# A change to a kernel

A Trainium2 kernel in raw Bass. Each change is traced through the code before it is run; then its result is given, and at the end why.

## The inputs

From the reference program:

~~~python
D_MODEL = 1024
BATCH = 1
SEQ = 512
DEPTH = 2
N_A_LAYERS = DEPTH // 2
N_B_LAYERS = DEPTH - N_A_LAYERS
A_HEADS = 16
A_HEAD_DIM = D_MODEL // A_HEADS
A_QKV_WIDTH = 3 * A_HEADS * A_HEAD_DIM
Q_BLOCK = 128
B_GROUPS = ((128, 1), (512, 4), (2048, 16))
B_N_GROUPS = len(B_GROUPS)
B_HEADS_PER_GROUP = 8
B_HEAD_DIM = 64
B_WINDOW_STEPS = 128
B_Q_WIDTH = B_N_GROUPS * B_HEADS_PER_GROUP * B_HEAD_DIM
B_OUT_WIDTH = B_HEADS_PER_GROUP * B_HEAD_DIM
B_KV_WIDTH = 2 * B_Q_WIDTH
ALIBI_TOTAL_HEADS = B_N_GROUPS * B_HEADS_PER_GROUP
D_FF = 2816
CONV_WIDTH = 3
RMS_EPS = 1e-6
CHUNK = 64
N_EVEN = (DEPTH + 1) // 2
N_ODD = DEPTH // 2
EPS = 1e-6
ROPE_THETA = 10000.0
GM_GROUPS = 4
GM_GROUP_DIM = 128
GM_WIDTH = GM_GROUPS * GM_GROUP_DIM
GM_BLOCK = 128
MLA_HEADS = 8
MLA_Q_RANK = 384
MLA_KV_RANK = 256
MLA_NOPE = 64
MLA_ROPE = 32
MLA_V = 64
MLA_QK = MLA_NOPE + MLA_ROPE
ATTN_BLOCK = 128
EVEN_IN = 2 * GM_WIDTH + MLA_Q_RANK + MLA_KV_RANK + MLA_ROPE
RET_HEADS = 4
def setup_inputs(seed=0):
    out = dict(first_inputs(seed))
    for name, value in second_inputs(seed + 1).items():
        if name != "x":
            out[name + "_2"] = value
    return out
def setup_inputs(seed=0):
    import zlib
    import numpy as np
    out = dict(_drawn_inputs(seed))
    spreads = {}
    factors = {'mla_q_a_norm_2': 4.993,
     'mla_kv_a_norm_2': 3.434,
     'mla_q_norm_2': 4.904,
     'mla_k_norm_2': 5.011,
     'gm_v_norm_2': 3.221,
     'gm_b_s_2': 2.843,
     'ret_out_norm_2': 3.09}
    for name, (base, spread) in spreads.items():
        noise = np.random.default_rng([zlib.crc32(name.encode()), seed]).standard_normal(out[name].shape)
        drawn = base * np.exp(spread * noise) if base else spread * noise
        out[name] = __import__('jax').numpy.asarray(drawn.astype(out[name].dtype))
    for name, factor in factors.items():
        out[name] = (out[name] * factor).astype(out[name].dtype)
    return out
~~~

## The kernel

This version passes the check below. Parts that the changes do not touch are left out, as marked.

~~~python
from contextlib import ExitStack
import numpy as np
import concourse.bass as bass
from concourse import mybir
F32 = mybir.dt.float32
F32R = mybir.dt.float32r
BF16 = mybir.dt.bfloat16
U16 = mybir.dt.uint16
ALU = mybir.AluOpType
ACT = mybir.ActivationFunctionType
AX = mybir.AxisListType.X
S = 512
# ... lines 13 to 18 left out
NSQ = 2
# ... lines 20 to 32 left out
    def __init__(self, key, matrix, K, groups, k0=0):
        self.key, self.matrix, self.K, self.k0 = key, matrix, K, k0
# ... lines 35 to 51 left out
def stages():
    out = []
    def add(*a):
# ... lines 55 to 86 left out
    def __init__(self, sem, step=1):
        self.sem, self.step, self.n, self.value, self.known = sem, step, 0, {}, False
# ... lines 89 to 100 left out
class Queue:
    def __init__(self, e):
        self.e, self.met = e, {}
    def wait_ge(self, sem, value):
        if value > self.met.get(id(sem), 0):
            self.met[id(sem)] = value
            self.e.wait_ge(sem, value)
# ... lines 108 to 112 left out
class Tiles:
    def __init__(self, nc):
        self.nc = nc
    def sb(self, scope, name, shape, dt=F32):
        return scope.enter_context(self.nc.sbuf_tensor("m_" + name, shape, dt))
# ... lines 118 to 121 left out
        self.n, self.par, self.h, self.segs = n, par, h, segs
        self.width = sum(s["n"] for s in segs)
class Unit:
    def __init__(self, n, p, part, parts, jobs, g=0):
        self.n, self.p, self.part, self.jobs, self.g = n, p, part, jobs, g
        self.first, self.final = part == 0, part == parts - 1
def causal_units(pairs):
    units, nj = [], 0
    for p in range(pairs):
        for part, qbs in enumerate([(0, 1), (2,), (3,)]):
            jobs = []
            for par in range(2):
# ... lines 134 to 138 left out
                jobs.append(Job(nj, par, 2 * p + par, segs))
                nj += 1
            units.append(Unit(len(units), p, part, 3, jobs))
    return units
# ... lines 143 to 149 stand in the diff
                for par in range(2):
                    segs, c0 = [], 0
                    for b in blks:
                        lo = max(0, b - 1) if g == 0 else b
# ... lines 154 to 156 left out
                    jobs.append(Job(nj, par, 2 * p + par, segs))
                    nj += 1
                units.append(Unit(len(units), p, part, len(lots), jobs, g))
# ... lines 160 to 171 left out
def build(nc, a):
    ST, NCH = stages()
    ctx = ExitStack()
    with ctx:
        tl = Tiles(nc)
        sb, ring = tl.sb, tl.ring
        def sem(name, step=1):
            s = Signal(ctx.enter_context(nc.semaphore(name)), step)
            signals.append(s)
            return s
        signals = []
        ps = [ctx.enter_context(nc.psum_tensor(f"ps{i}", [128, 512], F32)) for i in range(8)]
# ... lines 184 to 188 left out
        ident = sb(ctx, "ident", [128, 128])
        identb = sb(ctx, "identb", [128, 128], BF16)
# ... lines 191 to 193 left out
        diag = sb(ctx, "diag", [128, S])
        sqs = ring(ctx, "sq", NSQ, [128, S])
# ... lines 196 to 220 left out
        with ExitStack() as c:
            B_q = sb(c, "B_q", [128, 12, S])
# ... lines 223 to 225 left out
            B_top = sb(c, "B_top", [128, 4, 3, 8])
            B_rcr = sb(c, "B_rcr", [128, 16])
            with ExitStack() as c2:
                B_k = sb(c2, "B_k", [128, 12, S])
                B_bias = sb(c2, "B_bias", [128, 2, 512])
                B_P = ring(c2, "B_P", 6, [128, S])
# ... lines 232 to 239 stand in the diff
            E_k = sb(c, "E_k", [128, 8, S])
            E_v = sb(c, "E_v", [128, 4, 512])
            E_r3 = sb(c, "E_r3", [128, S], BF16)
            E_sel = sb(c, "E_sel", [128, 16, 128], BF16)
# ... lines 244 to 276 left out
        A_units, B_units, E_units = causal_units(8), dilated_units(), causal_units(4)
# ... lines 278 to 289 left out
        def bank(*key):
            return ps[bank_of.get(key, 0)]
        d_cf, d_id, d_idb, d_mk = (sem(f"d_{n}", 16) for n in ("cf", "id", "idb", "mk"))
# ... lines 293 to 305 stand in the diff
        s_lo, s_xlo, s_x, s_col, s_diag = (sem(f"s_{n}") for n in ("lo", "xlo", "x", "col", "diag"))
        s_ev, s_step, s_tap, s_gated, s_alo, s_olo, s_ones, s_acc = (
            sem(f"s_{n}") for n in ("ev", "step", "tap", "gated", "alo", "olo", "ones", "acc"))
        s_top, s_inv, s_prob, s_vpt, s_bout = (sem(f"s_{n}") for n in ("top", "inv", "prob", "vpt", "bout"))
        s_psq, s_zero, s_rot, s_hsum, s_kpe = (sem(f"s_{n}") for n in ("psq", "zero", "rot", "hsum", "kpe"))
        def tensor_program(e):
            q = Queue(e)
            free = [(s_ones.sem, 0)] * 8
            taken = {}
            def take(kind, *key):
                ids = dict(main=(0, 1, 2, 3, 4, 5), side=(6, 7), turn=(4, 5), score=(0, 1, 2, 3), out=(6, 7),
                           osc=(0, 1), opv=(2, 3, 4, 5))[kind]
                n = taken[kind] = taken.get(kind, -1) + 1
                bank_of[key] = b = ids[n % len(ids)]
                return b
# ... lines 321 to 327 left out
            def project(s, half, ready, evacuated, hooks={}):
                at = s.first
                for g in s.groups:
                    own = {m: take("main", s.key, m) for m in g}
                    for k in range(s.K):
                        for m in g:
                            w, o = weights(at // CT), at % CT * 128
                            q.wait_ge(*ready(k))
                            if k == 0:
                                q.wait_ge(*free[own[m]])
                            i = mm3(ps[own[m]][:, :], w[:, 0, o:o + 128], w[:, 1, o:o + 128], half(k, 0), half(k, 1),
                                    k == 0, k == s.K - 1)
                            ends = [("chunk", at // CT)] if at % CT == CT - 1 else []
                            if k == s.K - 1:
                                ends.append((s.key, m))
                                free[own[m]] = evacuated(m)
                            if g is s.groups[-1] and m == g[-1]:
                                ends.append((s.key, "k", k))
                            if ends:
                                i.then_inc(*s_mm(*ends))
                            at += 1
                            for hook in hooks.get(at - s.first, ()):
                                hook()
# ... lines 351 to 394 left out
            def xhalf(k, i):
# ... lines 396 to 400 left out
            def attention(pre, units, spec):
# ... lines 402 to 425 left out
                def turn(u):
                    for j in u.jobs:
                        b = take("turn", pre, "turn", j.n)
                        q.wait_ge(*(s_exp if pre == "B" else s_prob)[pre, j.n])
                        q.wait_ge(*free[b])
                        for o in range(0, j.width, 128):
                            i = e.transpose(ps[b][:, o:o + 128], P[j.n % 6][:, o:o + 128], ident[:, :])
                        i.then_inc(*s_turn((pre, j.n)))
                        free[b] = copied(j)[pre, j.n]
                def weighted(u):
# ... lines 436 to 439 left out
                    if u.first:
                        q.wait_ge(*free[b])
                    q.wait_ge(*spec["vready"])
                    lists = [[(j, s["c0"] + 128 * i, kb, s, i == 0, i == len(s["kbs"]) - 1) for s in j.segs
                              for i, kb in enumerate(s["kbs"])] for j in u.jobs]
                    for n in range(max(len(l) for l in lists)):
                        for l in lists:
                            if n < len(l):
                                j, c0, kb, s, first, final = l[n]
                                q.wait_ge(*copied(j)[pre, j.n])
                                i = e.matmul(ps[b][64 * j.par:64 * j.par + 64, spec["to"](u, s)],
                                             spec["v"](u, j, kb), PT[j.n % 4][:, c0:c0 + 128], start=first, stop=final)
                    i.then_inc(*s_pv((pre, u.n)))
                    if u.final:
# ... lines 454 to 466 stand in the diff
            def in_order(u, s):
                return slice(s["oc"], s["oc"] + 128)
            q.wait_ge(*s_ones["ones"])
            project(ST["ain"], xhalf, lambda k: s_xlo["mix0", k],
                    lambda m: s_step["forget", 0] if m == 24 else s_ev["ain", m],
                    {24: [xstat("mix0")], 32: [row("mix0")]})
            project_rows(ST["av"], xhalf, lambda k: s_xlo["mix0", k], lambda ci, tb: s_aev["av", ci, tb])
# ... lines 474 to 496 left out
            q.wait_ge(*free[b])
            q.wait_ge(*s_rowc["mix1"])
            for n in range(4):
                i = e.matmul(ps[b][:, n:n + 1], rb("mix1")[0:1, n:S:4], ones[0:1, 0:1], start=True, stop=True)
            i.then_inc(*s_tok("tok"))
            free[b] = s_aev["tok"]
            project_rows(ST["bv"], xhalf, lambda k: s_xlo["kvn", k], lambda ci, tb: s_aev["bv", ci, tb],
                         lambda ci: ci > 0)
            def B_tile(u):
                return 4 * u.g + u.p
            def B_tokens(u, s):
                return slice(s["oc"], s["oc"] + 128) if u.g == 0 else slice(s["qb"], S, 4)
# ... lines 509 to 515 stand in the diff
                                    ident[:, :])
                i.then_inc(*s_stats(p))
                free[b] = s_soft["rows", p]
            def B_back(p, kind):
                b = take(kind, "back", p)
                q.wait_ge(*free[b])
                q.wait_ge(*s_soft["rows", p])
                for n in range(4):
# ... lines 524 to 558 stand in the diff
                q=lambda u, j, s: B_q[64 * j.par:64 * j.par + 64, B_tile(u), 128 * s["qb"]:128 * s["qb"] + 128],
                k=lambda u, j, s: B_k[64 * j.par:64 * j.par + 64, B_tile(u), 128 * s["kbs"][0]:128 * s["kbs"][-1] + 128],
# ... lines 561 to 570 stand in the diff
            project(ST["ei"], xhalf, lambda k: s_xlo["fm", k], lambda m: s_ev["ei", m], hooks)
            project_rows(ST["eg"], xhalf, lambda k: s_xlo["fm", k], lambda ci, tb: s_aev["eg", ci, tb])
            b = take("side", "sums")
            counted = {"n": 0}
            def sums(tile, h, squared):
                def hook():
                    n = counted["n"]
                    counted["n"] += 1
                    b = bank_of["sums",]
                    if n == 0:
                        q.wait_ge(*free[b])
# ... lines 582 to 584 left out
                    e.matmul(ps[b][0:16, :], E_oneh[0:96, h, :], tile[0:96, :], start=n == 0, stop=n == 15,
                             skip_group_check=True).then_inc(*s_sums(h))
# ... lines 587 to 596 left out
            for g in range(4):
                b = take("main", "gate", g)
                q.wait_ge(*free[b])
                q.wait_ge(*s_zero["wt"])
# ... lines 601 to 604 left out
                i.then_inc(*s_gate(g))
# ... lines 606 to 608 left out
            def E_scale(h):
                for name in ("q", "k"):
                    b = take("turn", "scale", name, h)
                    q.wait_ge(*free[b])
# ... lines 613 to 678 left out
        def vector_program(e):
# ... lines 680 to 743 left out
            def out_projection(s, nm, gain, before):
                half = len(s.chunks) // 2
# ... lines 746 to 761 left out
            def attention(pre, units, spec):
# ... lines 763 to 768 left out
                def tops(u):
                    for j in u.jobs:
# ... lines 771 to 776 left out
                        for si, s in enumerate(j.segs):
                            sc = bank(pre, "score", j.n)[:, s["c0"]:s["c0"] + s["n"]]
                            if pre == "B":
                                q.wait_ge(*spec["biased"](u))
                                i = e.tensor_tensor_reduce(
                                    out=P[j.n % 6][:, s["c0"]:s["c0"] + s["n"]], in0=sc, in1=spec["bias"](u, j, s),
                                    scale=-1.0, scalar=3.0e38, op0=ALU.add, op1=ALU.min, accum_out=mx[:, si:si + 1])
                            else:
                                i = e.reduce_max(mx[:, si:si + 1], sc, AX, negate=True)
                        i.then_inc(*s_top((pre, j.n)))
                def turned(u):
                    j = u.jobs[1]
                    q.wait_ge(*s_turn[pre, j.n])
                    if j.n >= 4:
                        q.wait_ge(*s_pv[pre, (j.n - 4) // 2])
                    e.tensor_copy(spec["PT"][j.n % 4][:, 0:j.width],
                                  bank(pre, "turn", j.n)[:, 0:j.width]).then_inc(*s_vpt((pre, j.n)))
                def normalized(u):
                    for j in u.jobs:
                        ns = len(j.segs)
                        q.wait_ge(*s_exp[pre, j.n])
                        e.reciprocal(stt[j.n % 6][:, 12:12 + ns], columns(j)[0]).then_inc(*s_inv((pre, j.n)))
                    for j in u.jobs:
                        ns, p, st = len(j.segs), P[j.n % 6], stt[j.n % 6]
                        q.wait_ge(*s_inv[pre, j.n])
                        if ns == 4:
                            pv = p[:, :].rearrange("p (s n) -> p s n", s=4)
                            i = e.tensor_tensor(
                                pv, pv, st[:, 12:16].rearrange("p (s o) -> p s o", o=1).broadcast_to([128, 4, 128]), ALU.mult)
                        else:
                            for si, s in enumerate(j.segs):
                                c = slice(s["c0"], s["c0"] + s["n"])
                                i = e.tensor_scalar(p[:, c], p[:, c], st[:, 12 + si:13 + si], None, ALU.mult)
# ... lines 810 to 822 stand in the diff
            def nothing(u):
                pass
            def out_split(pre):
                def out(u):
                    p = u.p if pre == "A" else 4 + u.p
                    q.wait_ge(*s_ohi[pre, u.p])
                    e.tensor_tensor(xs[:, p, 1, :], bank(pre, "out", u.n)[:, :], xs[:, p, 0, :].bitcast(F32),
                                    ALU.subtract).then_inc(*s_olo((pre, u.p)))
# ... lines 831 to 842 left out
            for k in range(1, 8):
# ... lines 844 to 846 left out
                e.tensor_tensor(qsum[:, :], qsum[:, :], first_squares[k - 1][:, :], ALU.add).then_inc(*s_acc(("mix0", k)))
            factors("mix0", rc("mix0"))
            def forget(g):
                z, s1, s2, s3 = A_cw
                q.wait_ge(*s_mm["ain", 24])
                q.wait_ge(*s_rowc["mix0"])
                e.tensor_tensor(z[:, :], bank("ain", 24)[0:16, :], rb("mix0")[0:16, :], ALU.mult).then_inc(*s_step(("forget", 0)))
                q.wait_ge(*s_step["forget", 0])
                e.tensor_scalar(z[:, :], z[:, :], col("bf", 0, 0, 16), None, ALU.add).then_inc(*s_step(("forget", 1)))
            def forget_sum():
# ... lines 857 to 860 left out
                q.wait_ge(*s_soft["forget"])
                done(e.tensor_scalar(z[:, :], z[:, :], 0.0, None, ALU.min), 2)
                done(e.tensor_tensor(z[:, :], s1[:, :], z[:, :], ALU.subtract), 3)
                q.wait_ge(*s_zero["A"])
# ... lines 865 to 963 left out
            def bq(g):
                for m in g:
                    q.wait_ge(*s_mm["bq", m])
# ... lines 967 to 972 left out
            def bk(g):
                for m in g:
                    q.wait_ge(*s_mm["bk", m])
# ... lines 976 to 986 left out
            def chained(p, n, i):
                i.then_inc(*s_step(("lse", p, n)))
                q.wait_ge(*s_step["lse", p, n])
            def B_below(p):
                h = slice(2 * p, 2 * p + 2)
                top = B_top[:, :, 0, h]
                q.wait_ge(*s_soft["nat", p])
                chained(p, "top", e.tensor_reduce(top, B_nat[:, :, :, 1, h].rearrange("p n g h -> p n h g"), AX, ALU.min))
                e.tensor_tensor(B_share[:, :, :, h], B_nat[:, :, :, 1, h],
                                B_top[:, :, 0:1, h].broadcast_to([128, 4, 3, 2]),
                                ALU.subtract).then_inc(*s_step(("lse", p, "below")))
# ... lines 998 to 1016 stand in the diff
                q.wait_ge(*(s_bout if g else s_ohi)["B", 4 * g + p])
                e.tensor_tensor(o, o, bank("spread", p, g)[:, :], ALU.mult).then_inc(*s_step(("spread", p, g)))
                if g:
                    q.wait_ge(*s_step["spread", p, g])
                    if g == 2:
                        q.wait_ge(*s_step["mix", p, 1])
                    e.tensor_tensor(B_q[:, p, :], B_q[:, p, :], o, ALU.add).then_inc(*s_step(("mix", p, g)))
            def B_split(p):
                q.wait_ge(*s_xhi["bmix", p])
                e.tensor_tensor(xs[:, p, 1, :], B_q[:, p, :], xs[:, p, 0, :].bitcast(F32),
                                ALU.subtract).then_inc(*s_xlo(("bmix", p)))
            def B_out(u):
                t = 4 * u.g + u.p
                if u.g:
                    q.wait_ge(*s_pv["B", u.n])
# ... lines 1032 to 1048 stand in the diff
                    return B_bias[:, j.par, 256 - s["n"]:256]
                return B_bias[:, j.par, 128 + 128 * u.g:256 + 128 * u.g]
# ... lines 1051 to 1058 stand in the diff
            out_projection(ST["bout"], "ffn1", "ffn1", lambda m: s_x["f0.dn1", m])
            ffn_conv(1, "f1", "ffn1", "bout", "fm", "fm")
            def column(n, i):
                i.then_inc(*s_col(("both", n)))
                q.wait_ge(*s_col["both", n])
            def two_norms():
# ... lines 1065 to 1068 left out
                e.tensor_tensor(r2[:, 4:8], r2[:, 0:4], bank("stat", "m2_0")[:, 0:4], ALU.mult).then_inc(*s_col(("both", 1)))
# ... lines 1070 to 1073 left out
            def x_final(k):
                q.wait_ge(*s_rowc["fm"])
                q.wait_ge(*s_sq["m2_0", k])
                e.scalar_tensor_tensor(out=x[:, k, :], in0=x[:, k, :], scalar=col("fin", k), in1=rb("fm")[:, :],
                                       op0=ALU.mult, op1=ALU.mult).then_inc(*s_x(("fin", k)))
# ... lines 1079 to 1087 left out
            def scaled(m, t):
                q.wait_ge(*s_mm["ei", m])
                q.wait_ge(*s_rowc["m2_0"])
                return e.tensor_tensor(t[:, :], bank("ei", m)[:, :], R[:, :], ALU.mult)
            def ei(g):
                for m in g:
                    if m < 5:
                        t = E_t[m % 2]
                        if m >= 2:
                            q.wait_ge(*s_xlo["cs", m - 2])
# ... lines 1098 to 1100 left out
                        e.scalar_tensor_tensor(out=E_cs[:, m, 1, :], in0=t[:, :],
                                               scalar=col("qa", m) if m < 3 else col("kva", m - 3),
                                               in1=E_cs[:, m, 0, :].bitcast(F32), op0=ALU.mult,
                                               op1=ALU.subtract).then_inc(*s_xlo(("cs", m)))
# ... lines 1105 to 1174 left out
            def piece(i, n):
                i.then_inc(*s_step(("pieces", n)))
                q.wait_ge(*s_step["pieces", n])
# ... lines 1178 to 1213 left out
                    e.scalar_tensor_tensor(out=t[0:96, h, :], in0=bank("scale", name, h)[0:96, :],
                                           scalar=col("gq1" if name == "q" else "gk1", 0, 0, 96), in1=t[0:96, h, :],
                                           op0=ALU.mult, op1=ALU.mult).then_inc(*s_step(("scale", name, h)))
# ... lines 1217 to 1288 left out
        def scalar_program(e):
# ... lines 1290 to 1358 left out
            def out_projection(s, nm):
                half = len(s.chunks) // 2
# ... lines 1361 to 1371 left out
            def attention(pre, units, spec):
                P, PT, stt = spec["P"], spec["PT"], spec["st"]
                def exps(u):
                    for j in u.jobs:
                        ns, p, st = len(j.segs), P[j.n % 6], stt[j.n % 6]
                        total, top = spec["keep"](j) if pre == "B" else (st[:, 8:8 + ns], st[:, 4:4 + ns])
                        q.wait_ge(*s_top[pre, j.n])
# ... lines 1379 to 1381 left out
                        for si, s in enumerate(j.segs):
                            c = slice(s["c0"], s["c0"] + s["n"])
                            i = e.activation(p[:, c], of[:, c], ACT.Exp, bias=top[:, si:si + 1],
                                             scale=-1.0 if pre == "B" else 1.0, accum_out=total[:, si:si + 1])
                        i.then_inc(*s_exp((pre, j.n)))
                def turned(u):
                    for j in u.jobs[:1] if pre == "B" else u.jobs:
                        q.wait_ge(*s_turn[pre, j.n])
                        if j.n >= 4:
                            q.wait_ge(*s_pv[pre, (j.n - 4) // 2])
                        e.activation(PT[j.n % 4][:, 0:j.width], bank(pre, "turn", j.n)[:, 0:j.width],
# ... lines 1393 to 1405 stand in the diff
                    p = u.p if pre == "A" else 4 + u.p
                    e.activation(xs[:, p, 0, :], bank(pre, "out", u.n)[:, :], ACT.Copy).then_inc(*s_ohi((pre, u.p)))
                return out
# ... lines 1409 to 1415 left out
            def ain(g):
                if g[0] == 24:
                    z, s1, s2, s3 = A_cw
                    q.wait_ge(*s_step["forget", 1])
                    e.activation(s1[:, :], z[:, :], ACT.Abs).then_inc(*s_soft(("forget", 0)))
                    q.wait_ge(*s_soft["forget", 0])
                    e.activation(s1[:, :], s1[:, :], ACT.Exp, scale=-1.0).then_inc(*s_soft(("forget", 1)))
                    q.wait_ge(*s_soft["forget", 1])
                    q.wait_ge(*s_ones["ones"])
                    e.activation(s1[:, :], s1[:, :], ACT.Ln, bias=ones[0:16, 0:1]).then_inc(*s_soft("forget"))
            def rows_out(s, dest, scale, ready):
                def evacuate(g):
                    ci = s.groups.index(g)
                    for tb in range(4):
                        q.wait_ge(*s_mm[s.key, ci, tb])
                        q.wait_ge(*ready(ci))
                        e.activation(dest[:, tb, 512 * ci:512 * ci + 512], bank(s.key, ci, tb)[:, :], ACT.Copy,
                                     scale=scale(ci)[:, tb:tb + 1]).then_inc(*s_aev((s.key, ci, tb)))
# ... lines 1434 to 1438 left out
            def ffn_conv(n, key, nxt, gain):
                act, us, ts, vs = F_act[n], F_u[n], F_t[n], F_v[n]
                made = []
                for h in range(2):
                    up, dn = ST[f"{key}.up{h}"], ST[f"{key}.dn{h}"]
                    def high(j, up=up, h=h):
                        q.wait_ge(*s_gated[up.key, j])
                        if h:
                            q.wait_ge(*s_mm[f"{key}.dn0", 7])
                        e.activation(act[:, j, 0, :], vs[j % 2][:, :], ACT.Copy).then_inc(*s_ahi((up.key, j)))
                    def evacuate(g, up=up, high=high):
# ... lines 1450 to 1452 left out
                        for i, m in enumerate(g):
                            q.wait_ge(*s_ev[up.key, m])
                            e.activation(ts[(2 * j + i) % 4][:, :], us[(2 * j + i) % 4][:, 2:S + 2], ACT.Identity,
                                         scale=col(f"cw{n}", 3 * m + 2), bias=col(f"cb{n}", m)).then_inc(*s_conv((up.key, m)))
# ... lines 1457 to 1465 left out
            def ffn_gated(n, key, nxt, gain):
                act, ts, vs = F_act[n], F_t[n], F_v[n]
                for h in range(2):
                    up, dn = ST[f"{key}.up{h}"], ST[f"{key}.dn{h}"]
                    def high(j, up=up, h=h):
                        q.wait_ge(*s_gated[up.key, j])
                        if h:
                            q.wait_ge(*s_mm[f"{key}.dn0", 7])
                        e.activation(act[:, j, 0, :], vs[j % 2][:, :], ACT.Copy).then_inc(*s_ahi((up.key, j)))
# ... lines 1475 to 1495 left out
            def B_rows_out(p):
                q.wait_ge(*s_stats[p])
                if p:
                    q.wait_ge(*s_back[p - 1])
                e.activation(B_rows[0:32, :], bank("stats", p)[0:32, :], ACT.Copy).then_inc(*s_soft(("rows", p)))
# ... lines 1501 to 1507 stand in the diff
            def B_shares(p):
# ... lines 1509 to 1534 stand in the diff
                    e.activation(B_q[:, u.p, :], bank("B", "out", u.n)[:, :], ACT.Copy).then_inc(*s_ohi(("B", u.p)))
            over(ST["bq"], bq)
            over(ST["bk"], nothing)
            q.wait_ge(*s_tok["tok"])
            e.activation(B_rcr[:, 0:4], bank("tok")[:, 0:4], ACT.Copy).then_inc(*s_aev("tok"))
# ... lines 1540 to 1546 stand in the diff
            hi(ST["ei"].chunks[0] + 3)
            xnorms()
            def ei(g):
                for m in g:
                    if m < 5:
# ... lines 1552 to 1554 left out
                        e.activation(E_cs[:, m, 0, :], t[:, :], ACT.Copy, scale=col(nm, k)).then_inc(*s_xhi(("cs", m)))
# ... lines 1556 to 1567 left out
                    else:
                        q.wait_ge(*s_ev["ei", m])
                        e.activation(E_u[:, m - 6, :], E_t[m % 2][:, :], ACT.Gelu_apprx_tanh).then_inc(*s_soft(("u", m - 6)))
                        if m == 6:
                            row("kva", E_rb[1])
            def eg(g):
                for tb in range(4):
                    q.wait_ge(*s_mm["eg", 0, tb])
                    q.wait_ge(*s_col["both"])
                    e.activation(E_v[:, tb, :], bank("eg", 0, tb)[:, :], ACT.Gelu_apprx_tanh,
                                 scale=rc("m2_0")[:, tb:tb + 1]).then_inc(*s_aev(("eg", 0, tb)))
            def ek(g):
# ... lines 1580 to 1582 left out
                if m >= 2:
                    q.wait_ge(*s_sums[8 + m - 2])
# ... lines 1585 to 1628 left out
            def og(n):
                s = ST[f"og{n}"]
                def evacuate(g):
# ... lines 1632 to 1643 left out
                    if n:
                        q.wait_ge(*s_mm["oo0", 7])
                    e.activation(O_go[:, k, 0, :], t[:, :], ACT.Copy).then_inc(*s_ahi((s.key, k)))
# ... lines 1647 to 1652 left out
        def gpsimd_program(e):
            q = Queue(e)
            def load(out, src, d, event):
                e.dma_start(out, src).then_inc(*d(event))
# ... lines 1657 to 1663 left out
            load(A_sel[:, :, :].bitcast(U16), a["sel"], d_sel, "sel")
            e.memset(A_c3[:, :], 0.0)
            e.memset(A_onr[:, :], 1.0).then_inc(*s_zero("A"))
            def margins(n, after):
                q.wait_ge(*after)
                for u in F_u[n]:
                    i = e.memset(u[:, 0:2], 0.0)
                i.then_inc(*s_zero(("F", n)))
            margins(0, s_mm["aout", 7])
# ... lines 1673 to 1688 stand in the diff
            load(E_sel[:, :, :].bitcast(U16), a["sel"], d_selE, "sel")
            load(E_wt[:, :, :], a["gmw"], d_gmw, "gmw")
            load(E_bB[:, :, :], a["gmb"], d_gmb, "gmb")
            load(E_oneh[:, :, :], a["oneh"], d_oneh, "oneh")
            load(E_rope[:, :], a["ropem"], d_rope, "rope")
            e.memset(E_r3[:, :], 0.0).then_inc(*s_zero("E"))
            q.wait_ge(*s_zero["E"])
            q.wait_ge(*d_gmw["gmw"])
            e.memset(E_wt[64:128, :, 0:64], 0.0).then_inc(*s_zero("wt"))
            q.wait_ge(*s_zero["wt"])
# ... lines 1699 to 1701 left out
            q.wait_ge(*s_mm["f2.dn1", 7])
# ... lines 1703 to 1713 left out
            for h in range(4):
                for n in range(4):
# ... lines 1716 to 1724 left out
                    e.tensor_tensor(sqs[0][:, :], o, o, ALU.mult).then_inc(*s_hsum((h, n, "square")))
                    q.wait_ge(*s_hsum[h, n, "square"])
                    e.tensor_tensor(t[:, :], t[:, :], sqs[0][:, :], ALU.add).then_inc(*s_hsum((h, n)))
        def sync_program(e):
            q = Queue(e)
            e.dma_start(cf[:, :], a["cf"]).then_inc(*d_cf("cf"))
            def load(c):
                if c >= NRAW:
                    q.wait_ge(*s_hi[c - NRAW])
                    q.wait_ge(*s_lo[c - NRAW])
                e.dma_start(raw[c % NRAW][:, :], a["w"][c]).then_inc(*d_w[c % NRAW](("w", c)))
# ... lines 1736 to 1741 left out
            for k in range(8):
                q.wait_ge(*s_x["f3.dn1", k])
# ... lines 1744 to 1756 left out
def host_consts():
    f = np.float32
    o = {}
    def bits(v):
        return (np.ascontiguousarray(v).view(np.uint32) >> 16).astype(np.uint16)
    o["ident"] = np.eye(128, dtype=f)
    o["identb"] = bits(np.eye(128, dtype=f))
    m = np.zeros((128, 2, 128), f)
    i = np.arange(128)
    m[:, 0, :] = np.where(i[:, None] >= i[None, :], 0.0, NEG)
    m[:, 1, :] = np.where(i[:, None] // 64 >= i[None, :] // 64, 0.0, NEG)
    o["maskb"] = bits(m)
    sel = np.zeros((128, 16, 128), f)
    for h in range(16):
# ... lines 1771 to 1783 stand in the diff
    d1 = i[:, None] - i[None, :]
    for h in range(8):
        bias[:, h, 0:256] = np.where((d0 >= 0) & (d0 <= 128), -slopes[0, h] * d0.astype(f), NEG)
# ... lines 1787 to 1789 left out
    oneh = np.zeros((128, 16, 16), f)
# ... lines 1791 to 1795 left out
        return (np.arange(S, dtype=f)[:, None] * inv[None, :]).astype(np.float64).T
# ... lines 1797 to 1897 left out
~~~

## The check

Each version is built for the chip and then run in the instruction-level simulator with its race detector on. The run must end, and the outputs must be finite and agree with the reference within bounds. A version can fail by a data race, a semaphore race, a deadlock, NaN or inf, wrong values, a read of memory that it has not written, or a refusal by the build. The simulator fills memory that was never written with NaN and refuses most reads of bytes that still belong to an earlier tile.

## Change 1, to the kernel above

~~~diff
--- before.py
+++ after.py
@@ -143,7 +143,7 @@
 def dilated_units():
     units, nj = [], 0
     for p in range(4):
-        for g in range(3):
+        for g in (1, 2, 0):
             lots = [[(0, 1), (2, 3)], [(0, 1, 2, 3)], [(0, 1, 2, 3)]][g]
             for part, blks in enumerate(lots):
                 jobs = []
@@ -232,8 +232,6 @@
                 B_PT = ring(c2, "B_PT", 4, [128, S])
                 B_st = ring(c2, "B_st", 6, [128, 16])
         B_rows = qsum
-        B_a3, B_pc = diag[:, :].bitcast(BF16)[:, 0:512], diag[:, :].bitcast(BF16)[:, 512:896].rearrange("p (n c) -> p n c", n=4)
-        B_selp = [sqs[i][:, 0:384].bitcast(BF16).rearrange("p (n s) -> p n s", n=6) for i in range(2)]
         B_share, B_rest = (sqs[i][:, 384:480].rearrange("p (n g h) -> p n g h", n=4, g=3) for i in range(2))
         with ExitStack() as c:
             E_q = sb(c, "E_q", [128, 8, S])
@@ -293,13 +291,12 @@
         d_x = [sem(f"d_x{i}", 16) for i in range(4)]
         d_w = [sem(f"d_w{i}", 16) for i in range(NRAW)]
         d_sel, d_selE = (sem(f"d_{n}", 16) for n in ("sel", "selE"))
-        d_selp = [sem(f"d_selp{i}", 16) for i in range(2)]
         d_bias = [sem(f"d_bias{g}", 16) for g in range(2)]
         d_gmw, d_gmb, d_oneh, d_rope = (sem(f"d_{n}", 16) for n in ("gmw", "gmb", "oneh", "rope"))
         d_ropeo, d_decay, d_out = (sem(f"d_{n}", 16) for n in ("ropeo", "decay", "out"))
         s_mm, s_stat, s_row, s_score, s_turn, s_pv = (sem(f"s_{n}") for n in ("mm", "stat", "row", "score", "turn", "pv"))
-        s_sums, s_gate, s_tok, s_stats, s_back, s_alpha, s_spread, s_scale = (
-            sem(f"s_{n}") for n in ("sums", "gate", "tok", "stats", "back", "alpha", "spread", "scale"))
+        s_sums, s_gate, s_tok, s_stats, s_back, s_spread, s_scale = (
+            sem(f"s_{n}") for n in ("sums", "gate", "tok", "stats", "back", "spread", "scale"))
         s_hi, s_xhi, s_sq, s_root, s_rowc = (sem(f"s_{n}") for n in ("hi", "xhi", "sq", "root", "rowc"))
         s_conv, s_silu, s_ahi, s_aev, s_soft, s_exp, s_pt, s_ohi = (
             sem(f"s_{n}") for n in ("conv", "silu", "ahi", "aev", "soft", "exp", "pt", "ohi"))
@@ -454,13 +451,15 @@
                         free[b] = spec["evacuated"](u)
                 n = len(units)
                 for i in range(n + 3):
+                    if 2 <= i <= n + 1 and pre == "B":
+                        turn(units[i - 2])
                     if i < n:
                         spec["before"](units[i])
                         scores(units[i])
-                    spec["among"](i)
                     if i >= 3:
                         weighted(units[i - 3])
-                    if 2 <= i <= n + 1:
+                    spec["among"](i)
+                    if 2 <= i <= n + 1 and pre != "B":
                         turn(units[i - 2])
             def nothing(u):
                 pass
@@ -509,7 +508,7 @@
             def B_stats(p, kind):
                 b = take(kind, "stats", p)
                 q.wait_ge(*free[b])
-                q.wait_ge(*s_exp["B", B_units[4 * p + 3].jobs[-1].n])
+                q.wait_ge(*s_exp["B", B_units[4 * p + 1].jobs[-1].n])
                 q.wait_ge(*s_zero["B"])
                 for r in range(4):
                     i = e.transpose(ps[b][0:32, r:S:4], B_stat[:, r, :, :, :].rearrange("p g w h -> p (g w h)"),
@@ -524,35 +523,27 @@
                     i = e.transpose(ps[b][:, 32 * n:32 * n + 32], B_rows[0:32, 128 * n:128 * n + 128], ident[0:32, 0:32])
                 i.then_inc(*s_back(p))
                 free[b] = s_soft["nat", p]
-            def B_alpha(p, kind):
-                b = take(kind, "alpha", p)
-                q.wait_ge(*free[b])
-                q.wait_ge(*s_step["pieces", "B", p])
-                for n in range(4):
-                    i = e.transpose(ps[b][:, 0:256].bitcast(BF16)[0:96, 128 * n:128 * n + 128], B_pc[:, n, :], identb[:, :])
-                i.then_inc(*s_alpha(p))
-                free[b] = s_soft["alpha", p]
             def B_spread(p, g, kind):
                 b = take(kind, "spread", p, g)
                 q.wait_ge(*free[b])
-                q.wait_ge(*s_soft["alpha", p])
-                q.wait_ge(*d_selp[p // 2]["selp"])
-                e.matmul(ps[b][:, :], B_selp[p // 2][0:96, 3 * (p % 2) + g, :], B_a3[0:96, :], start=True,
-                         stop=True).then_inc(*s_spread((p, g)))
+                q.wait_ge(*s_step["share", p])
+                for n in range(4):
+                    share = B_share[:, n, g, 2 * p:2 * p + 2].rearrange("p (h o) -> p h o", o=1).broadcast_to([128, 2, 64])
+                    i = e.matmul(ps[b][:, 128 * n:128 * n + 128], share, ident[:, :], start=True, stop=True)
+                i.then_inc(*s_spread((p, g)))
                 free[b] = s_step["spread", p, g]
             def B_among(i):
                 for p in range(4):
-                    n = i - 4 * p - 3
+                    n = i - 4 * p
                     if n == 2:
                         B_stats(p, "score")
                     if n == 3:
                         B_back(p, "score")
-                    if n == 5:
-                        B_alpha(p, "score")
-                    if n in (6, 7) and p < 3:
-                        B_spread(p, 0 if n == 6 else 2, "score")
-                        if n == 6:
-                            B_spread(p, 1, "score")
+                    if n == 6:
+                        B_spread(p, 0, "score")
+                        B_spread(p, 1, "score")
+                    if n == (7 if p < 3 else 6):
+                        B_spread(p, 2, "score")
             attention("B", B_units, dict(
                 P=B_P, PT=B_PT, before=nothing, among=B_among, to=B_tokens, vready=s_aev["bv", 2, 3],
                 ready=lambda u, j: [s_ev["bq", B_tile(u)], s_ev["bk", B_tile(u)]],
@@ -561,10 +552,7 @@
                 more=lambda j, s: [],
                 v=lambda u, j, kb: B_v[:, kb, 512 * u.g + 64 * j.h:512 * u.g + 64 * j.h + 64],
                 evacuated=lambda u: (s_bout if u.g else s_ohi)["B", B_tile(u)]))
-            def B_last(g):
-                return lambda: B_spread(3, g, "side")
-            project(ST["bout"], xhalf, lambda k: s_xlo["bmix", k], lambda m: s_x["bout", m],
-                    {4: [lambda: B_alpha(3, "side")], 6: [B_last(0), B_last(1)], 8: [B_last(2)]})
+            project(ST["bout"], xhalf, lambda k: s_xlo["bmix", k], lambda m: s_x["bout", m])
             ffn("f1", "ffn1", after_outproj("ffn1"))
             hooks = {8: [xstat("fm"), xstat("m2_0")], 15: [row("m2_0")], 22: [row("fm")], 31: [xstat("qa", 3)],
                      44: [row("qa")], 46: [xstat("kva", 2)], 62: [row("kva")]}
@@ -810,13 +798,13 @@
                         i.then_inc(*s_prob((pre, j.n)))
                 n = len(units)
                 for i in range(n + 3):
+                    if 2 <= i <= n + 1 and pre == "B":
+                        turned(units[i - 2])
                     if i < n:
                         spec["before"](units[i])
                         tops(units[i])
                     if 1 <= i <= n and pre != "B":
                         normalized(units[i - 1])
-                    if 2 <= i <= n + 1 and pre == "B":
-                        turned(units[i - 2])
                     spec["among"](i)
                     if i >= 3 and units[i - 3].final:
                         spec["out"](units[i - 3])
@@ -998,19 +986,12 @@
             def B_shares(p):
                 h = slice(2 * p, 2 * p + 2)
                 share, rest = B_share[:, :, :, h], B_rest[:, :, :, h]
-                def piece(n):
-                    return B_pc[:, :, 32 * n:32 * n + 24].rearrange("p n (g h) -> p n g h", g=3)[:, :, :, h]
                 q.wait_ge(*s_soft["shares", p])
                 chained(p, 0, e.tensor_tensor(rest, share, B_nat[:, :, :, 0, h], ALU.mult))
                 chained(p, 1, e.reduce_sum(B_top[:, :, 1, h], rest.rearrange("p n g h -> p n h g"), AX))
                 chained(p, 2, e.reciprocal(B_top[:, :, 2, h], B_top[:, :, 1, h]))
-                chained(p, 3, e.tensor_tensor(share, share, B_top[:, :, 2:3, h].broadcast_to([128, 4, 3, 2]), ALU.mult))
-                q.wait_ge(*s_zero["B2"])
-                chained(p, 4, e.tensor_copy(piece(0), share))
-                chained(p, 5, e.tensor_tensor(rest, share, piece(0), ALU.subtract))
-                chained(p, 6, e.tensor_copy(piece(1), rest))
-                chained(p, 7, e.tensor_tensor(rest, rest, piece(1), ALU.subtract))
-                e.tensor_copy(piece(2), rest).then_inc(*s_step(("pieces", "B", p)))
+                e.tensor_tensor(share, share, B_top[:, :, 2:3, h].broadcast_to([128, 4, 3, 2]),
+                                ALU.mult).then_inc(*s_step(("share", p)))
             def B_mix(p, g):
                 o = B_q[:, 4 * g + p, :]
                 q.wait_ge(*s_spread[p, g])
@@ -1032,17 +1013,17 @@
                     e.tensor_copy(B_q[:, t, :], bank("B", "out", u.n)[:, :]).then_inc(*s_bout(("B", t)))
             def B_among(i):
                 for p in range(4):
-                    n = i - 4 * p - 3
-                    if n == 3:
+                    n = i - 4 * p
+                    if n == 4:
                         B_below(p)
-                    if n == 4:
+                    if n == 5:
                         B_shares(p)
-                    if n == 6:
+                    if n == 7:
                         B_mix(p, 0)
                         B_mix(p, 1)
-                    if n == 7:
+                    if n == 8:
                         B_mix(p, 2)
-                    if n == 8:
+                    if n == 9:
                         B_split(p)
             def B_bias_of(u, j, s):
                 if u.g == 0:
@@ -1051,8 +1032,6 @@
             q.wait_ge(*s_zero["B"])
             attention("B", B_units, dict(P=B_P, PT=B_PT, st=B_st, before=nothing, among=B_among, keep=B_keep, bias=B_bias_of,
                                          biased=lambda u: d_bias[min(u.g, 1)]["bias", u.p], out=B_out))
-            B_split(2)
-            B_shares(3)
             for g in range(3):
                 B_mix(3, g)
             B_split(3)
@@ -1393,13 +1372,15 @@
                                      ACT.Copy).then_inc(*s_pt((pre, j.n)))
                 n = len(units)
                 for i in range(n + 3):
+                    if 2 <= i <= n + 1 and pre == "B":
+                        turned(units[i - 2])
                     if i < n:
                         exps(units[i])
                     spec["among"](i)
                     if i >= 3 and units[i - 3].final:
                         q.wait_ge(*s_pv[pre, units[i - 3].n])
                         spec["out"](units[i - 3])
-                    if 2 <= i <= n + 1:
+                    if 2 <= i <= n + 1 and pre != "B":
                         turned(units[i - 2])
             def out_split(pre):
                 def out(u):
@@ -1501,7 +1482,7 @@
             def B_nat_out(p):
                 q.wait_ge(*s_back[p])
                 if p:
-                    q.wait_ge(*s_step["pieces", "B", p - 1])
+                    q.wait_ge(*s_step["lse", p - 1, 0])
                 e.activation(B_nat[:, :, 1:3, :, :].rearrange("p n g w h -> p n (g w h)"),
                              bank("back", p)[:, 0:128].rearrange("p (n c) -> p n c", n=4),
                              ACT.Copy).then_inc(*s_soft(("nat", p)))
@@ -1509,26 +1490,19 @@
                 share = B_share[:, :, :, 2 * p:2 * p + 2]
                 q.wait_ge(*s_step["lse", p, "below"])
                 e.activation(share, share, ACT.Exp, scale=-1.0).then_inc(*s_soft(("shares", p)))
-            def B_alpha_out(p):
-                q.wait_ge(*s_alpha[p])
-                if p:
-                    q.wait_ge(*s_spread[p - 1, 2])
-                e.activation(B_a3[0:96, :], bank("alpha", p)[:, 0:256].bitcast(BF16)[0:96, :],
-                             ACT.Copy).then_inc(*s_soft(("alpha", p)))
             def B_split(p):
                 q.wait_ge(*s_step["mix", p, 2])
                 e.activation(xs[:, p, 0, :], B_q[:, p, :], ACT.Copy).then_inc(*s_xhi(("bmix", p)))
             def B_among(i):
                 for p in range(4):
-                    n = i - 4 * p - 3
+                    n = i - 4 * p
                     if n == 2:
                         B_rows_out(p)
                     if n == 3:
                         B_nat_out(p)
+                    if n == 4:
                         B_shares(p)
-                    if n == 5:
-                        B_alpha_out(p)
-                    if n == 7:
+                    if n == 8:
                         B_split(p)
             def B_out(u):
                 if u.g == 0:
@@ -1540,7 +1514,6 @@
             over(ST["bv"], rows_out(ST["bv"], B_v, lambda ci: rc("mix1") if ci == 0 else B_rcr,
                                     lambda ci: s_aev["tok"] if ci else s_col["mix1"]))
             attention("B", B_units, dict(P=B_P, PT=B_PT, st=B_st, among=B_among, keep=B_keep, out=B_out))
-            B_alpha_out(3)
             B_split(3)
             out_projection(ST["bout"], "ffn1")
             ffn_conv(1, "f1", "fm", "fm")
@@ -1673,16 +1646,10 @@
             q.wait_ge(*s_mm["f0.dn1", 7])
             e.memset(B_stat[:, :, :, :, :], 0.0).then_inc(*s_zero("B"))
             for u in B_units:
-                if u.n == 4:
-                    q.wait_ge(*s_mm["bv", 2, 3])
-                    for half in range(2):
-                        load(B_selp[half][:, :, :].bitcast(U16), a["selp"][:, 6 * half:6 * half + 6, :], d_selp[half], "selp")
-                    e.memset(B_pc[:, :, :], 0.0).then_inc(*s_zero("B2"))
-                    q.wait_ge(*s_zero["B2"])
                 if u.first and u.g < 2:
                     a0, a1 = (0, 256) if u.g == 0 else (256, 512)
                     if u.p:
-                        q.wait_ge(*s_top["B", B_units[u.n - (3 if u.g == 0 else 2)].jobs[-1].n])
+                        q.wait_ge(*s_top["B", B_units[u.n - 3].jobs[-1].n])
                     load(B_bias[:, :, a0:a1], a["biasB"][:, 2 * u.p:2 * u.p + 2, a0:a1], d_bias[u.g], ("bias", u.p))
             margins(1, s_mm["bout", 7])
             q.wait_ge(*s_mm["f1.dn1", 7])
@@ -1771,13 +1738,6 @@
         for b in (0, 32, 64):
             sel[b + h, h, :] = 1.0
     o["sel"] = bits(sel)
-    selp = np.zeros((128, 12, 128), f)
-    for p in range(4):
-        for g in range(3):
-            for b in (0, 32, 64):
-                selp[b + 8 * g + 2 * p, 3 * p + g, :64] = 1.0
-                selp[b + 8 * g + 2 * p + 1, 3 * p + g, 64:] = 1.0
-    o["selp"] = bits(selp)
     slopes = np.exp2(-8.0 * np.arange(1, 25) / 24).astype(f).reshape(3, 8)
     bias = np.full((128, 8, 512), NEG, f)
     d0 = i[:, None] + 128 - np.arange(256)[None, :]
~~~

### Trace

1. The diff in order.
- `dilated_units`: order per pair becomes g = 1, 2, 0, so units are 4p (g1), 4p+1 (g2), 4p+2 and 4p+3 (g0).
- The views `B_a3`, `B_pc`, `B_selp` and semaphores `d_selp`, `s_alpha` go.
- Tensor attention loop: for B, `turn` moves to the front of the trip; for all, `among` moves behind `weighted`.
- `B_stats` waits on the exps of unit 4p+1 instead of 4p+3.
- `B_alpha` goes; `B_spread` becomes four fp32 matmuls of a broadcast `B_share` against `ident`.
- Tensor `B_among`: stats n=2, back n=3, spreads 0 and 1 at n=6, spread 2 at n=7 (p=3: n=6), with n = i - 4p. The hooks in the `bout` projection go.
- Vector: `turned` first for B; `B_shares` ends in `("share", p)`; `B_among` has below 4, shares 5, mixes 0 and 1 at 7, mix 2 at 8, split 9; the tail loses two calls.
- Scalar: `turned` first for B; `B_nat_out` waits on `("lse", p-1, 0)`; rows 2, nat 3, shares 4, split 8; alpha goes.
- Gpsimd: the `selp` load and `B_pc` memset go; the bias wait is `u.n - 3` for both groups. Host: `selp` goes.

2. Statistics with the new order. Is waiting on unit 4p+1 enough for `B_stats`? `B_nat_out` writes `B_nat[:, :, 1:3, ...]` from 32 columns, which are 2 groups x 2 x 8 heads, so the transposes carry only g1 and g2, units 4p and 4p+1. The exps of 4p+1 follow both tops. Enough. `B_keep` is left out, but this layout leaves group 0 to be kept in `B_nat` directly.

3. Group 0 values in `B_nat`. `B_below(p)` at vector trip 4p+4 reads the tops of 4p+3, written by the vector engine at trip 4p+3. It waits on `s_soft["nat", p]`, issued on the scalar queue after `exps(4p+3)`, which waited on `s_top` for those jobs. `B_shares(p)` at trip 4p+5 reads totals; `turned(4p+3)` at the head of that trip waits on `s_turn`, whose transpose waited on `s_exp`. For p=3 that is trip 17, inside the limit `i <= n + 1`. Both reads are covered.

4. Rewriting. Does `B_nat_out(p)` overwrite values still being read? The last reader of `B_nat` for p-1 is the multiply that increments `("lse", p-1, 0)`, which is the new wait. `B_stat` is next written by `tops(4p+4)` behind a score issued after `B_stats(p)`; the Trainium skill (TensorE) states that matmuls complete in program order. Closed.

5. Bias slots. Unit 4 (g1, p=1) waits on the top of unit 1, the last g2 reader of columns 256:512. Unit 6 (g0) waits on unit 3, the last reader of 0:256. With `u.n - 3` both name the right unit.

6. New matmul. `share` is [128, 2, 64] with a zero step, fp32, and `ident` is [128, 128] fp32. Output column 128n+t of row (h, c) is the share of token t in block n for head h. The four starts in one bank write disjoint columns and none accumulates; the PSUM page of the Trainium skill says `first_mm` clears bits, not data. The values are right, and `s_step["share", p]` orders the write.

7. Turn and out banks. `turn(i-2)` needs exps of trip i-2 and copies of trip i-1; `turned(i-2)` needs `s_pv` of unit i-4, issued at trip i-1. Out banks 6 and 7 alternate over three tiles per pair; p=1 g2 at trip 8 reuses the bank of p=0 g0, which the scalar queue evacuates at trip 6. No cycle here.

8. Score banks, counted by hand. `take` with "score" rotates over four banks; a unit takes two, one per job (`bank(pre, "score", j.n)`). From a relative count of 0:
- trip 0: 0, 1; trip 1: 2, 3; trip 2: 4, 5, stats0 6; trip 3: 7, 8, back0 9; trip 4: 10, 11; trip 5: 12, 13.
- trip 6: scores 14, 15; then `B_among(6)`: p=0, n=6 gives spread(0,0) 16 and spread(0,1) 17; p=1, n=2 gives stats1 18.
- trip 7: scores 19 and 20.
Take 20, the second job of unit 7, falls on the same bank as take 16, spread(0,0), whatever the starting offset, because exactly four takes separate them.

9. Who frees that bank? `B_spread` sets `free[b] = s_step["spread", p, g]`, so the bank opens when the vector engine runs the multiply in `B_mix(0, 0)`. Vector `B_among` runs it at `n == 7`, trip 7 for p=0. The vector order in trip 7 is `turned(units[5])`, `tops(units[7])`, then `among(7)`. `tops(units[7])` must read the score of the second job, which the tensor queue cannot issue until `free[b]` is met. The body of `scores` and the wait lines of `tops` are left out; the bank protocol (`free`, `s_score`) and the reads of `sc` require both waits. If the score wait were absent, spread(0,0) would be overwritten before its reader.

10. Can either side get past? The tensor queue is in order: `turn(units[5])` passes, the first score's bank wait (take 19, bank of take 15, freed by `tops(6)`) passes, the second stalls. The vector engine stalls in `tops(units[7])`; `B_mix(0, 0)` is behind it. Neither the scalar nor the gpsimd queue increments `("spread", 0, 0)`. The loop closes.

11. Was the old timing subject to this? Old spreads 0 and 1 came at n=6 of `i - 4p - 3`, and the mixes also at n=6, in the same trip and before the next `tops`. The new mixes are one trip later than the spreads, so the slack of one trip is gone.

12. Remaining places. The p=3 spreads at trip 18 have no later scores, and the vector tail mixes them. A left-out declaration of `selp` cannot be judged. Nothing earlier than trip 7 fails.

13. Weighing. The cycle in trip 7 is fixed by queue order and the bank rotation, independent of timing, and is met before any output. The forecast is a deadlock between tensor scores of unit 7 and vector `tops(units[7])`.

Verdict before the run: it deadlocks (chance of passing: 5 in 100).

### Result

The version was refused by the build.

~~~text
AssertionError: matmul: the stationary operand (lhsT) lowers to [[512, 128], [1, 2], [0, 64]], which must be a [K, M] pattern with exactly one free dimension (got 3 dims including the partition dim); slice or rearrange lhsT so its free dims merge (the compiler back end: "RHS AP can only have one free dimension")
  line 547, in tensor_program: attention("B", B_units, dict(
  line 461, in attention: spec["among"](i)
  line 543, in B_among: B_spread(p, 0, "score")
  line 532, in B_spread: i = e.matmul(ps[b][:, 128 * n:128 * n + 128], share, ident[:, :], start=True, stop=True)
~~~

## Trying a fix

The message refuses the stationary operand of the new matmul in `B_spread`: `[[512, 128], [1, 2], [0, 64]]` is 128 partitions, two heads at step 1, and 64 copies at step 0. Those steps cannot merge, so two free dimensions remain where one is allowed. The change set this off with `broadcast_to([128, 2, 64])`. A repair has to supply one head per matmul: `[128, 1]` broadcast to `[128, 64]`, written to that head's 64 partitions, as `weighted` does. No other printed matmul carries such a broadcast.

The build stopped before the cycle of trace steps 8 to 10 could show. Take 20 waits on `("spread", 0, 0)`, which vector trip 7 gives only after `tops(units[7])`. Issuing spreads 0 and 1 at n=7 for p < 3 closes it and keeps the vector order and its tail.

~~~diff
--- before.py
+++ after.py
@@ -529,6 +529,8 @@
                 q.wait_ge(*s_step["share", p])
                 for n in range(4):
-                    share = B_share[:, n, g, 2 * p:2 * p + 2].rearrange("p (h o) -> p h o", o=1).broadcast_to([128, 2, 64])
-                    i = e.matmul(ps[b][:, 128 * n:128 * n + 128], share, ident[:, :], start=True, stop=True)
+                    for c in range(2):
+                        share = B_share[:, n, g, 2 * p + c:2 * p + c + 1].broadcast_to([128, 64])
+                        i = e.matmul(ps[b][64 * c:64 * c + 64, 128 * n:128 * n + 128], share, ident[:, :],
+                                     start=True, stop=True)
                 i.then_inc(*s_spread((p, g)))
                 free[b] = s_step["spread", p, g]
@@ -540,5 +542,5 @@
                     if n == 3:
                         B_back(p, "score")
-                    if n == 6:
+                    if n == (7 if p < 3 else 6):
                         B_spread(p, 0, "score")
                         B_spread(p, 1, "score")
~~~

Each stationary operand now has one free dimension, and the eight outputs fill the bank without overlap. In trip 7 the score takes become 17 and 18, the spreads 19 to 21 and `B_back(1)` 22. Scores 23 and 24 wait on mixes of vector trip 7, and score 25 on the mix of trip 8, all ahead of their `tops`. Left-out score waits and a zero-step stationary operand are the remaining risks; a pass is likely. Chance of passing: 80 in 100.

The patched version passed the check.

The run confirms that the build takes a zero-step operand of `[128, 64]` and that the outputs agree, in the simulator with its race detector, not on a chip. The patch cures the refusal. The try's "has to supply one head per matmul" is too strong: a dense `[128, 128]` copy of the view, made before the matmul, would also have one free dimension. No run tested the second hunk alone: the cycle it removes rests on left-out lines of `scores` and `tops`, though the try states it flatly. That hunk gives up issuing spreads 0 and 1 a trip before their mixes for p < 3.

## Why change 1 failed

The rule that decides comes from the message: the stationary operand of a matmul is a [K, M] pattern with exactly one free dimension. A step over neighbouring heads followed by a zero step has no single step that replaces both, so this view cannot be passed whole; the patch splits it by head.

Before the change, `B_selp[p // 2][0:96, 3 * (p % 2) + g, :]` stood in that place, a plain slice with one free dimension. The copying over 64 rows lay in the host's `selp` data, not in the access pattern.

On a chip. The build refuses this version, so no program exists and nothing reaches a chip.

The trace in hindsight. Step 6 went wrong. It writes "`share` is [128, 2, 64] with a zero step" and then checks only the values, the bank columns, the `has_written` bits and the semaphore that orders the write. That a stationary operand may carry two free dims was assumed. The printed matmuls that pass (`E_oneh[0:96, h, :]`, `rb("mix1")[0:1, n:S:4]`) use one free dim there. Step 12's "Nothing earlier than trip 7 fails" is false too: the refused call is emitted in trip 6. Step 13's forecast of a deadlock was wrong as a prediction of the result, since the build stopped first.

The deadlock of steps 8 to 10 was never run. Its count recounts correctly: take 20 meets the bank of take 16, which `B_mix(0, 0)` frees only behind the `tops` that needs take 20. It rests on `scores` taking one bank per job and waiting on `free`, and on `tops` waiting for each score, in lines left out. The patched version does not have that cycle: for the first three pairs all spreads come at n=7, so groups 0 and 1 are mixed in the trip of their spreads, before the next trip's `tops`. Group 2 is mixed at n=8, before its bank comes round to a score in the trip after.

To carry over. When a change feeds a broadcast or rearranged view to a matmul as the stationary operand, write out its [step, count] list and check that everything after the partition dim merges into one free dimension. Do this before checking the values or the schedule, since the build refuses the operand first.
